# A change to a kernel

A Trainium2 kernel in raw Bass. Each change is traced through the code before it is run; then its result is given, and at the end why.

## The inputs

From the reference program:

~~~python
D_MODEL = 1024
BATCH = 1
SEQ = 256
DEPTH = 2
DEC_BATCH = 8
DEC_SEQ = 8
PAST_LEN = 1024
PAGE_SIZE = 128
H_A = 6
H_B = 6
H_C = 4
N_HEADS_TOT = H_A + H_B + H_C
D_HEAD = D_MODEL // N_HEADS_TOT
D_MIX = N_HEADS_TOT * D_HEAD
D_C = D_HEAD // 2
H_IDX = 8
D_IDX = D_HEAD
TOPK_MAX = 256
DIL_CFG = ((128, 1), (512, 4), (2048, 16))
A_WIN = 2048
N_BUCKETS = 32
MAX_DIST = 128
D_FF = 4 * D_MODEL
Q_BLOCK = 128
DN_ALPHA = (2 * DEPTH) ** 0.25
DN_BETA = (8 * DEPTH) ** -0.25
LN_EPS = 1e-5
PROJ_SIZES = (H_A * D_HEAD, H_A * D_HEAD, H_A * D_HEAD,
              H_B * D_HEAD, H_B * D_HEAD, H_B * D_HEAD,
              H_IDX * D_IDX, D_IDX, H_IDX,
              H_C * 2 * D_C, H_C * 2 * D_C, H_C * 2 * D_C)
N_IN = sum(PROJ_SIZES)
kernel_name = 'hybrid_dilated_dsa_diff_decoder'
~~~

The reference program's inputs, by name, type and shape:

~~~text
x_prompt: float32 [1, 256, 1024]
x_sample: float32 [8, 8, 1024]
cache_a_k: float32 [2, 8, 1024, 6, 64]
cache_a_v: float32 [2, 8, 1024, 6, 64]
cache_b_k: float32 [2, 80, 128, 6, 64]
cache_b_v: float32 [2, 80, 128, 6, 64]
cache_b_ik: float32 [2, 80, 128, 64]
cache_c_k: float32 [2, 80, 128, 4, 2, 32]
cache_c_v: float32 [2, 80, 128, 4, 64]
page_table: int32 [8, 8]
c_prompt: float32 [1, 1024]
c_sample: float32 [8, 1024]
rel_bias: float32 [32, 16]
w_ada_mix: float32 [2, 1024, 3072]
b_ada_mix: float32 [2, 3072]
w_in: float32 [2, 1024, 3656]
lam: float32 [2, 4, 32]
subln_g: float32 [2, 64]
w_o: float32 [2, 1024, 1024]
ln1_g: float32 [2, 1024]
ln1_b: float32 [2, 1024]
w_ada_mlp: float32 [2, 1024, 3072]
b_ada_mlp: float32 [2, 3072]
w_up: float32 [2, 1024, 4096]
w_down: float32 [2, 4096, 1024]
ln2_g: float32 [2, 1024]
ln2_b: float32 [2, 1024]
~~~

## The kernel

This version passes the check below. Parts that the changes do not touch are left out, as marked.

~~~python
import math
from contextlib import ExitStack
import numpy as np
import concourse.bass as bass
from concourse import mybir
F32 = mybir.dt.float32
BF16 = mybir.dt.bfloat16
I32 = mybir.dt.int32
ALU = mybir.AluOpType
ACT = mybir.ActivationFunctionType
AX_X = mybir.AxisListType.X
ds = bass.ds
P = 128
D = 1024
KD = D // P
DEPTH = 2
TP = 256
NB = 8
NT = 8
TS = NB * NT
T = TP + TS
PAST = 1024
L = PAST + NT
PAGE = 128
NPG = PAST // PAGE
N_PHYS = 80
HA = HB = 6
HC = 4
HI = 8
H = HA + HB + HC
DH = 64
DC = 32
FF = 4096
NCOND = 1 + NB
TOPK_P = min(256, TP // 4)
TOPK_S = min(256, L // 4)
ALPHA = (2 * DEPTH) ** 0.25
EPS = 1e-5
FAR = -1e30
TAKEN = -3e38
LAM_INIT = [0.8 - 0.6 * math.exp(-0.3 * l) for l in range(DEPTH)]
QI, QA, QB, QC, KA, KB, KC, KI, WI = 0, 4, 7, 10, 12, 15, 18, 20, 21
NZ = 22
VA, VB, VC = 0, 384, 768
ADA_T, V_T, FEAT_T, WO_T, UP_T, DOWN_T = 24, 8, 20, 8, 32, 32
RING = 4
V_AT = ADA_T
FEAT_AT = V_AT + V_T
ADA2_AT = FEAT_AT + FEAT_T
WO_AT = ADA2_AT + ADA_T
UP_AT = WO_AT + WO_T
DOWN_AT = UP_AT + UP_T
TILES = DOWN_AT + DOWN_T
AT = {"mix": 0, "v": V_AT, "feat": FEAT_AT, "mlp": ADA2_AT, "wo": WO_AT, "up": UP_AT, "down": DOWN_AT}
def some(kind, l, first, last):
    return [(kind, l, i) for i in range(first, last)]
def weave(dense, ada):
    out, taken = [], 0
    for n, d in enumerate(dense):
        upto = len(ada) // 2 * (n + 1) // len(dense) * 2
        out += [d, *ada[taken:upto]]
        taken = upto
    return out
INDEXED = [QI + i for i in range(4)]
FEATS = [QA, QA + 1, QA + 2, KA, KA + 1, KA + 2, QC, KC]
LATE = [QC + 1, KC + 1, QB, QB + 1, QB + 2, KB, KB + 1, KB + 2]
MADE = INDEXED + [KI, WI] + FEATS + LATE
MADE_AT = {m: n for n, m in enumerate(MADE)}
BESIDE = [(some("mix", 0, 16, ADA_T) if l == 0 else []) + some("mlp", l, 0, 16) for l in range(DEPTH)]
GAP = [some("mlp", l, 16, 20) for l in range(DEPTH)]
def mlp_tiles(l):
    dense = some("up", l, 0, UP_T) + some("down", l, 0, DOWN_T)
    mix = some("mix", l + 1, 0, ADA_T) if l + 1 < DEPTH else []
    return dense[:4] + weave(dense[4:8], some("mlp", l, 20, ADA_T)) + weave(dense[8:60], mix) + dense[60:]
def proj_tiles(l):
    dense = [("feat", l, m) for m in FEATS] + some("v", l, 0, V_T)
    return dense[:1] + weave(dense[1:13], BESIDE[l]) + dense[13:]
START = [2, 1]
DOTS = [{6: 2, 7: 2, 8: 3, 9: 3, 10: 3, 11: 3}, {5: 2, 6: 2, 7: 2, 8: 2, 9: 2, 10: 3, 11: 3}]
def dots_behind(l, n):
    upto = [sum(c for m, c in DOTS[l].items() if m < x) for x in (n, n + 1)]
    return range(*upto)
FIRST = some("mix", 0, 0, 16)
INDEX = [[("feat", l, m) for m in INDEXED] for l in range(DEPTH)]
PROJ = [proj_tiles(l) for l in range(DEPTH)]
MID = [[("feat", l, m) for m in LATE] for l in range(DEPTH)]
MIXOUT = [some("wo", l, 0, WO_T) for l in range(DEPTH)]
MLP = [mlp_tiles(l) for l in range(DEPTH)]
STREAM = FIRST + [t for l in range(DEPTH) for t in (*INDEX[l], *PROJ[l], *MID[l], *MIXOUT[l], *GAP[l], *MLP[l])]
PLACE = {t: n for n, t in enumerate(STREAM)}
DIST0 = L - 1
NDIST = DIST0 + P
REP = 16
G = 32
RC = 2 * G
A_W = NPG * HA * DH
ROW = 1024
K_AT, CK_AT, CV_AT, V_AT_ = 0, NPG * 384, NPG * 512, NPG * 640
SLOT = NPG * ROW
CHECKED = "every page number was checked where the indexer's keys of the first layer were loaded"
UNITS = 2 * NB
ITEMS = 16
PAGES = NPG * 16
PAIRS = NB // 2
P_ADA, P_LN, P_SUB, P_NLAM, P_COEF = 0, 48, 80, 81, 82
NPAR = 83
AT_O = [0, 1, 2, 4, 5, 6, 3, 7]
class Signal:
    def __init__(self, sem, per, depth=0, each=1):
        self.sem, self.per, self.each, self.spare = sem, per, each, depth * each
    def done(self, l, n):
        return (l * self.per + n + 1) * self.each + self.spare
    def free(self, l, n):
        return (l * self.per + n + 1) * self.each
class Unit:
    def __init__(self, n):
        self.n, self.b, self.s, self.second = n, n % NB, n % 2, n >= NB
        self.q, self.k, self.qc, self.kc = (QB, KB, QC + 1, KC + 1) if self.second else (QA, KA, QC, KC)
        self.v, self.vc = (VB, VC + P) if self.second else (VA, VC)
        self.o = 4 if self.second else 0
SLOTS = [*([n] for n in range(13)), [13, 14], [15], [ITEMS]]
def item(n):
    qt, g = n % 2, (6, 0, 1, 2, 7, 3, 4, 5)[n // 2]
    return qt, g, (P if qt == 0 else TP), (2 if g < 6 else 4)
def repeat(ap, n):
    return bass.AP(ap.tensor, ap.offset, [*[list(x) for x in ap.ap], [0, n]])
def program(nc, a, out):
    ctx = ExitStack()
    with ctx:
        def sb(name, shape, dt=F32):
            return ctx.enter_context(nc.sbuf_tensor(name, shape, dt))
        def sem(name):
            return ctx.enter_context(nc.semaphore(name))
# ... lines 134 to 160 left out
        S = sb("S", [P, 2, L])
        znew = sb("znew", [P, 2 * (TS - NT) + NT])
        ptbuf = sb("ptbuf", [P, 9 * P])
        PT = ptbuf[:, :].rearrange("p (j r) -> p j r", j=9)
# ... lines 165 to 210 left out
        dist_s = nc.dram_tensor("dist_sample", [H, REP, NDIST], F32, kind="Internal").ap()
        psf = ctx.enter_context(nc.psum_tensor("psf", [P, 8 * 512], F32))
# ... lines 213 to 304 left out
        N_FIRST = 16 * len(first)
        N_CONST = 16 * len(consts)
        N_DIST = 16 * (HA + HB + 2 * HC + P // REP)
        UNIT = [Unit(n) for n in range(UNITS)]
        def used(t):
            return PLACE[t] + 1
        def in_bank(m):
            return bank[(2, 5, 6, 7)[m]]
        def late_bank(i):
            return bank[5 if i else 3]
        def gn_bank(c):
            return bank[(4, 2)[c]]
        def v_bank(g, tt):
            return (0, 1, 5, 6)[2 * g + tt]
        def up_bank(m):
            return bank[(5, 6, 0, 1)[m] if m < 4 else 6 + m % 2]
        def wo_bank(m):
            return bank[(5, 6, 0, 1)[m % 4]]
        def mean_bank(j):
            return bank[(2, 0)[j]]
        def square_bank(j):
            return bank[(7, 1)[j]]
        def ada_group(t):
            kind, l, i = t
            return 12 * l + (6 if kind == "mlp" else 0) + i // 4
        def loaded(l, u):
            i = u.n // 2
            return (128 + 4 * PAGES) * l + (128 + PAGES * (i - 3) if u.second else 32 * (i + 1))
        @block.sync
        def _(sp):
            def load(t):
                kind, l, i = t
                n = PLACE[t]
                if n >= RING:
                    sp.wait_ge(tile_used, n - RING + 1)
                sp.dma_start(ring[:, n % RING].rearrange("p k m -> p (k m)"),
                             a["tiles"][l * TILES + AT[kind] + i]).then_inc(ld_w[n % RING], 16)
            def copy_cache(l, n):
                b, p0 = n // 4, 32 * (n % 4)
                sp.dma_start(out["cache_a"][l * NB + b, p0:p0 + 32, :],
                             a["cache_a"][l * NB + b, p0:p0 + 32, :]).then_inc(st_a, 16)
            def pages(b, why=None):
                sp.sem_inc(passed, 1)
                _, at = nc.values_load_multi_w_load_instructions(ptab[0:1, ds(b * NPG, NPG)], [mybir.EngineType.SP],
                                                                 min_val=0, max_val=N_PHYS - 1,
                                                                 skip_runtime_bounds_check_because=why)
                return at
            def load_pages(l, at, pool, w0, dst, signal):
                for j in range(NPG):
                    sp.dma_start(dst[:, j, :], pool[ds(at[j] + l * N_PHYS, 1), :, w0:w0 + dst.shape[2]]
                                 .rearrange("o p w -> (o p) w")).then_inc(signal, 16)
            def load_ik(l, b):
                load_pages(l, pages(b), a["pool_ik"], 0, ik[b], ld_ik[b])
            def load_a(l, u, half, *fours):
                for e in fours:
                    n, at = A_W // 2, (K_AT, V_AT_)[half]
                    sp.dma_start(kv[:, u.s, at + n * e:at + n * e + n],
                                 a["cache_a"][l * NB + u.b, :, half * A_W + n * e:half * A_W + n * e + n]
                                 ).then_inc((ld_k, ld_v)[half][u.s], 16)
            def load_b(l, u, at, half):
                load_pages(l, at, a["pool_bv" if half else "pool_bk"], 0, (k_in, v_in)[half][u.s], (ld_k, ld_v)[half][u.s])
            def load_c(l, u, at, half):
                load_pages(l, at, a["pool_cv" if half else "pool_ck"], P * u.second, (ck_in, cv_in)[half][u.s],
                           (ld_ck, ld_cv)[half][u.s])
# ... lines 369 to 392 left out
            for l in range(DEPTH):
# ... lines 394 to 406 left out
                for t in PROJ[l]:
                    load(t)
                    if t[0] == "mix" or t[0] == "mlp":
                        if l == 0 and d > 3 and biases < N_DIST // 16:
                            sp.wait_ge(st_dist, 16)
                            load_bias(biases)
                            load_bias(biases + 1)
                            biases += 2
                        continue
                    if l == 0 and d < 2:
                        load_ik(l, d + 2)
                    if d in (2, 3):
                        if l == 0 and d == 2:
                            sp.wait_ge(st_dist, 16)
                        load_a(l, UNIT[0], 0, d - 2)
# ... lines 422 to 440 left out
                def load_keys(u, at):
                    if u.second:
                        load_b(l, u, at, 0)
                    else:
                        load_a(l, u, 0, 0, 1)
                        load_c(l, u, at, 0)
# ... lines 447 to 449 left out
                for u in UNIT[:-2]:
                    then, after = UNIT[u.n + 2], UNIT[u.n + 3] if u.n + 3 < UNITS else None
                    at, was = pages(after.b, CHECKED) if after else None, at
                    if after:
                        sp.wait_ge(u_s.sem, u_s.done(l, u.n + 1))
                        load_keys(after, at)
                    if u.n + RING - 1 < len(MID[l]):
                        load(MID[l][u.n + RING - 1])
                    sp.wait_ge(u_o.sem, u_o.done(l, u.n))
# ... lines 459 to 469 left out
                for t in MLP[l]:
                    load(t)
                    if t[0] == "up" or t[0] == "down":
                        if d == 4:
                            sp.wait_ge(v_set.sem, v_set.done(l, 7))
# ... lines 475 to 477 left out
                        if d == 8:
                            sp.wait_ge(z_set.sem, z_set.done(l, NZ - 1))
                            sp.dma_start(out["z"][l], zT[:, KA:KI + 1, :]).then_inc(st_state, 16)
                        if d % 2 == 1 and d > 3:
                            copy_cache(l, d // 2 - 2)
                        if l + 1 < DEPTH and 8 <= d < 24 and d % 2 == 0:
                            load_ik(l + 1, d // 2 - 4)
                        d += 1
# ... lines 486 to 503 left out
            def modulate_sample(scale, add, k):
                hs = hT[:, k, TP:T].rearrange("p (b t) -> p b t", t=NT)
                pool.tensor_tensor(hs, xT[:, k, TP:T].rearrange("p (b t) -> p b t", t=NT),
                                   repeat(scale[:, k, 1:NCOND], NT), ALU.mult)
                pool.drain()
                pool.tensor_tensor(hs, hs, repeat(add[:, k, 1:NCOND], NT), ALU.add).then_inc(h_sample.sem, 1)
# ... lines 510 to 547 left out
        def _(act):
# ... lines 549 to 556 left out
            def ada_out(t):
                n = ada_group(t)
                act.wait_ge(tile_used, used(t))
                if n:
                    act.wait_ge(ada_tp, n)
                act.activation(adarow[:], bank[3], ACT.Copy).then_inc(ada_row, 1)
# ... lines 563 to 568 left out
            def pages(b, why=None):
                act.sem_inc(passed, 1)
                _, at = nc.values_load_multi_w_load_instructions(ptab[0:1, ds(b * NPG, NPG)],
                                                                 [mybir.EngineType.Activation], min_val=0, max_val=N_PHYS - 1,
                                                                 skip_runtime_bounds_check_because=why)
                return at
            def load_ik(b):
                at = pages(b)
                for j in range(NPG):
                    act.dma_start(ik[b][:, j, :], a["pool_ik"][ds(at[j], 1)].rearrange("o p w -> (o p) w")
                                  ).then_inc(ld_ik[b], 16)
# ... lines 580 to 583 left out
            for l in range(DEPTH):
                if l:
                    act.wait_ge(st_state, 48 * l)
                def feature(m, ps):
                    act.wait_ge(tile_used, used(("feat", l, m)))
                    act.activation(zT[:, m, :], ps[:, 0:T], ACT.Copy, scale=zscale[:, m:m + 1]).then_inc(z_set.sem, 1)
# ... lines 590 to 598 left out
                def dots(n):
                    w = P if n < HI else TP
                    act.wait_ge(pd_ps.sem, pd_ps.done(l, n))
                    act.wait_ge(pd_acc.sem, pd_acc.free(l, n))
                    act.activation(S[:, n % 4 // 2, 256 * (n % 2):256 * (n % 2) + w], bank[5 + n % 2][:, 0:w], ACT.Relu
                                   ).then_inc(pd_relu.sem, 1)
                def sample_dots(i):
                    act.wait_ge(sd_ps.sem, sd_ps.done(l, i))
                    act.wait_ge(sc_ps.sem, sc_ps.free(l, i))
                    act.activation(S[:, i % 2, 0:PAST], psf[:, 5 * 512:5 * 512 + PAST], ACT.Relu).then_inc(sd_relu.sem, 1)
                def beside(n):
                    d = n - START[l]
                    if 0 <= d < PAIRS:
                        sample_dots(d)
                    if d == 0:
                        act.wait_ge(sn_ps.sem, sn_ps.done(l, 0))
                        act.activation(rnew[:], bank[7][:, 128:128 + PAIRS * NT], ACT.Relu).then_inc(sn_relu.sem, 1)
                    if n == min(DOTS[l]):
                        act.wait_ge(sc_ps.sem, sc_ps.done(l, PAIRS - 1))
                    for k in dots_behind(l, n):
                        dots(k)
                def exp_unit(u):
                    act.wait_ge(u_logit.sem, u_logit.done(l, u.n))
                    act.activation(znew[:, TS - NT:TS], S[:, 0, PAST:L], ACT.Exp, bias=nmx[:, u.s, 0:1],
                                   accum_out=sm[:, u.s, 1:2])
                    act.activation(S[:, 0, 0:PAST], S[:, 0, 0:PAST], ACT.Exp, bias=nmx[:, u.s, 0:1],
                                   accum_out=sm[:, u.s, 0:1]).then_inc(u_exp.sem, 1)
                n = 0
                for t in PROJ[l]:
                    kind, _, i = t
                    if kind == "mix" or kind == "mlp":
                        if i % 4 == 3:
                            ada_out(t)
# ... lines 632 to 634 left out
                    beside(n)
                    if l == 0 and n == 0:
                        load_ik(7)
                    if kind == "v" and i == V_T - 2:
                        exp_unit(UNIT[0])
                    if kind == "v" and i % 4 == 3:
                        g = i // 4
                        act.wait_ge(tile_used, used(t))
# ... lines 643 to 647 left out
                    n += 1
                feature(LATE[0], late_bank(0))
                def load_c_keys(u, at):
                    for j in range(NPG):
                        act.dma_start(ck_in[u.s][:, j, :],
                                      a["pool_ck"][ds(at[j] + l * N_PHYS, 1), :, P:2 * P].rearrange("o p w -> (o p) w")
                                      ).then_inc(ld_ck[u.s], 16)
                def turned_unit(u):
                    act.wait_ge(u_tp.sem, u_tp.done(l, u.n))
                    act.wait_ge(u_o.sem, u_o.free(l, u.n))
                    act.activation(PT[0:TS, NPG, :], bank[2][0:TS, 256:384], ACT.Copy).then_inc(u_nset.sem, 1)
                    for e in range(2):
                        ins = act.activation(ptbuf[:, 512 * e:512 * e + 512], bank[3 + e], ACT.Copy)
                    ins.then_inc(u_tset.sem, 1)
                def exp_item(n):
                    qt, g, w, maps = item(n)
                    act.wait_ge(i_logit.sem, i_logit.done(l, n))
                    for m in range(maps):
                        v = S[:, 1, w * m:w * m + w]
                        ins = act.activation(v, v, ACT.Exp, bias=nmxi[:, m:m + 1], accum_out=smi[:, m:m + 1])
                    ins.then_inc(i_exp.sem, 1)
                def turned_item(n):
                    qt, g, w, maps = item(n)
                    act.wait_ge(i_tp.sem, i_tp.done(l, n))
                    act.wait_ge(i_o.sem, i_o.free(l, n))
                    act.activation(PTi[:, 0:2 * w], bank[7][:, 0:2 * w], ACT.Copy).then_inc(i_tset.sem, 1)
                def root(c):
                    act.wait_ge(gn_ps.sem, gn_ps.done(l, c))
                    act.activation(sq[:, c, :], gn_bank(c)[:, 0:T], ACT.Sqrt, bias=epsc[:]).then_inc(gn_std.sem, 1)
                for u in UNIT:
                    slots = SLOTS[u.n]
                    turned_unit(u)
                    if slots[0]:
                        turned_item(slots[0] - 1)
                    if u.n + 1 < UNITS:
                        exp_unit(UNIT[u.n + 1])
                    if slots[0] < ITEMS:
                        exp_item(slots[0])
                    if NB <= u.n + 3 < UNITS:
                        at = pages(UNIT[u.n + 3].b, CHECKED)
                        load_c_keys(UNIT[u.n + 3], at)
                    for k in slots[1:]:
                        turned_item(k - 1)
                        exp_item(k)
                    if u.n + 1 < len(LATE):
                        feature(LATE[u.n + 1], late_bank(u.n + 1))
                root(0)
                root(1)
                def squares(j, k):
                    act.wait_ge(res_set.sem, res_set.done(l, KD * j + k))
                    act.wait_ge(ln_acc.sem, ln_acc.free(l, (KD - 1) * j + k) if k < KD - 1
                                else ln_acc.done(l, (KD - 1) * j + k - 2))
                    act.activation(sq[:, k % 2, :], xT[:, k, :], ACT.Square).then_inc(ln_sq.sem, 1)
                def norm(j):
# ... lines 702 to 704 left out
                    act.activation(rstd[:], rstd[:], ACT.Sqrt, bias=epsc[:]).then_inc(ln_std.sem, 1)
                    if j == 0 and GAP[l]:
                        ada_out(GAP[l][3])
                    if j == 0 or l + 1 < DEPTH:
                        for k in range(KD):
                            act.wait_ge(ln_n.sem, ln_n.done(l, KD * j + k))
                            act.activation(hT[:, k, 0:TP], xT[:, k, 0:TP], ACT.Identity, scale=gain[:, k, 0:1],
                                           bias=shift[:, k, 0:1]).then_inc(h_prompt.sem, 1)
                    for k in range(KD):
                        if j == 0 or l + 1 < DEPTH:
                            act.wait_ge(h_prompt.sem, h_prompt.done(l + j, KD * (1 - j) + k))
                            act.wait_ge(h_sample.sem, h_sample.done(l + j, KD * (1 - j) + k))
# ... lines 717 to 737 left out
        def _(pe):
            for signal in (u_s, u_tp, u_o, i_tp, i_o, sc_ps):
                pe.sem_inc(signal.sem, signal.spare)
            def slot_of(t):
                n = PLACE[t]
                pe.wait_ge(ld_w[n % RING], 16 * (n // RING) + 16)
                return n % RING
            def wide(s, kk):
                return ring[:, s].rearrange("p (e b) m -> p e (b m)", e=2)[:, kk, :]
            def h_wait(l, j, k):
                pe.wait_ge(h_prompt.sem, h_prompt.done(l, KD * j + k))
                pe.wait_ge(h_sample.sem, h_sample.done(l, KD * j + k))
            def chunk(t, ps, rhs):
                s = slot_of(t)
                for k in range(KD):
                    ins = pe.matmul(ps[:, 0:T], ring[:, s, k, :], rhs[:, k, :], start=k == 0, stop=k == KD - 1)
                ins.then_inc(tile_used, 1)
            def four_by_chunks(l, j, tiles, to):
                slots = [slot_of(t) for t in tiles]
                for k in range(KD):
                    h_wait(l, j, k)
                    for m in range(4):
                        ins = pe.matmul(to(m)[:, 0:T], ring[:, slots[m], k, :], hT[:, k, :], start=k == 0,
                                        stop=k == KD - 1)
                        if k == KD - 1:
                            ins.then_inc(tile_used, 1)
            def ada_tile(t):
                n, i = ada_group(t), t[2] % 4
                if i == 0 and n:
                    pe.wait_ge(ada_row, n)
                s = slot_of(t)
                for kk in range(2):
                    c = 2 * i + kk
                    g = c % 4
                    ins = pe.matmul(bank[3][G * g:G * g + G, :], cz[:, c, :], wide(s, kk), start=c < 4, stop=c >= 4)
                ins.then_inc(tile_used, 1)
                return n if i == 3 else None
            def ada_turn(n):
                pe.wait_ge(ada_row, n + 1)
                if n:
                    pe.wait_ge(ada_set, n)
                for q in range(4):
                    ins = pe.matmul(bank[4][:, G * q:G * q + G], adarow[:, P * q:P * q + P], sumG[:], start=True,
                                    stop=True)
                ins.then_inc(ada_tp, 1)
            def sums(l, j):
                pe.wait_ge(ln_acc.sem, ln_acc.done(l, (KD - 1) * (j + 1) - 1))
                pe.matmul(mean_bank(j)[:, 0:T], onesd[:], acc[:, 0, :], start=True, stop=False)
                pe.matmul(square_bank(j)[:, 0:T], onesd[:], acc[:, 1, :], start=True, stop=False)
                pe.wait_ge(res_set.sem, res_set.done(l, KD * j + KD - 1))
                pe.matmul(mean_bank(j)[:, 0:T], onesd[:], xT[:, KD - 1, :], start=False, stop=True)
                pe.wait_ge(ln_sq.sem, ln_sq.done(l, KD * j + KD - 1))
                pe.matmul(square_bank(j)[:, 0:T], onesd[:], sq[:, (KD - 1) % 2, :], start=False, stop=True
                          ).then_inc(ln_mm.sem, 1)
            pe.wait_ge(silu_done, 1)
            for n, t in enumerate(FIRST):
                ada_tile(t)
                if n == 3:
# ... lines 796 to 799 left out
                    pe.wait_ge(sum_set, 1)
                if n >= 4 and n % 4 == 0:
                    ada_turn(n // 4 - 1)
            ada_turn(3)
            pe.wait_ge(zeroed, 2)
            for l in range(DEPTH):
# ... lines 806 to 812 left out
                def prompt_dots(n):
                    qt, h = n // HI, n % HI
                    w = P if qt == 0 else TP
                    q = slice(64 * (h % 2), 64 * (h % 2) + 64)
                    pe.wait_ge(pd_relu.sem, pd_relu.free(l, n))
                    pe.matmul(bank[5 + n % 2][:, 0:w], zT[q, QI + h // 2, P * qt:P * qt + P], zT[q, KI, 0:w],
                              start=True, stop=True).then_inc(pd_ps.sem, 1)
                def pair_dots(i):
                    for b in (2 * i, 2 * i + 1):
                        pe.wait_ge(ld_ik[b], PAGES * l + PAGES)
                    pe.wait_ge(sd_relu.sem, sd_relu.free(l, i))
                    for q in range(2):
                        for s in range(2):
                            pe.matmul(bank[5 + q][64 * s:64 * s + 64, :], qi[:, i, s, :],
                                      ik[2 * i + s][:, 4 * q:4 * q + 4, :], start=True, stop=True)
                    pe.drain()
                    pe.sem_inc(sd_ps.sem, 1)
                def pair_sums(i):
                    pe.wait_ge(sd_relu.sem, sd_relu.done(l, i))
                    for q in range(2):
                        pe.matmul(bank[2][64 * q:64 * q + 64, :], wall[:, i, :], S[:, i % 2, 512 * q:512 * q + 512],
                                  start=i == 0, stop=i == PAIRS - 1)
                    pe.matmul(bank[7][0:TS, 256:256 + NT], wall[:, i, :], rnew[:, NT * i:NT * i + NT],
                              start=i == 0, stop=i == PAIRS - 1)
                    pe.drain()
                    pe.sem_inc(sc_ps.sem, 1)
                def beside(n):
# ... lines 840 to 867 left out
                    if d == PAIRS:
                        pe.sem_inc(sc_sum.sem, 1)
                    if n == min(DOTS[l]):
                        pe.wait_ge(sd_relu.sem, sd_relu.done(l, PAIRS - 1))
                    for k in dots_behind(l, n):
                        prompt_dots(k)
                def keys_wait(u):
                    pe.wait_ge(ld_k[u.s], loaded(l, u))
                    pe.wait_ge(ld_ck[u.s], PAGES * (NB * l + u.n // 2 + 1))
                def values_wait(u):
                    pe.wait_ge(ld_v[u.s], loaded(l, u))
                    pe.wait_ge(ld_cv[u.s], PAGES * (NB * l + u.n // 2 + 1))
                def logits(u):
# ... lines 881 to 887 left out
                    for q in range(3):
                        w = 512 if q < 2 else NT
                        if q == 2 and u.n:
                            pe.wait_ge(u_nset.sem, u_nset.done(l, u.n - 1))
                        for c in range(4):
# ... lines 893 to 895 left out
                            else:
                                rhs = zT[:, u.k + c if c < 3 else u.kc, t0:t0 + NT]
                            masked = u.second and c < 3
                            ins = pe.matmul(psf[G * c:G * c + G, 512 * q:512 * q + w], qs[:, u.s, G * c:G * c + G], rhs,
                                            start=True, stop=not masked)
                            if q == 2 and not masked:
                                ins.then_inc(u_s.sem, 1)
                        if u.second:
# ... lines 904 to 908 left out
                def turn(u):
# ... lines 910 to 918 left out
                    else:
                        pe.wait_ge(z_set.sem, z_set.done(l, MADE_AT[LATE[0]]))
                    pe.sem_inc(passed, 1)
                    for j in range(NPG // 2):
# ... lines 923 to 938 left out
                def turn_out(u):
                    pe.wait_ge(u_oset.sem, u_oset.done(l, u.n))
                    pe.matmul(bank[3][:, P:P + 64], osb[:], turnO[:], start=True, stop=True).then_inc(u_ot.sem, 1)
                def item_logits(n):
                    qt, g, w, maps = item(n)
                    pe.wait_ge(i_logit.sem, i_logit.free(l, n))
                    if n < len(LATE):
                        pe.wait_ge(z_set.sem, z_set.done(l, MADE_AT[LATE[n]]))
                    for m in range(maps):
                        if m == 2:
# ... lines 949 to 954 left out
                        topk = 3 <= g < 6
                        if topk and m == 0:
                            pe.wait_ge(psel_set.sem, psel_set.done(l, 0))
                        ins = pe.matmul(dst, zT[q, cq, P * qt:P * qt + P], zT[q, ck, 0:w], start=True, stop=not topk)
                        if topk:
                            ins = pe.matmul(dst, ident16[:], psel[:, psel_at[qt]:psel_at[qt] + w], start=False, stop=True)
                        if m >= maps - 2:
                            ins.then_inc(i_s.sem, 1)
                def item_turn(n):
                    qt, g, w, maps = item(n)
                    pe.wait_ge(i_p.sem, i_p.done(l, n))
                    pe.wait_ge(i_out.sem, i_out.free(l, n))
                    for kt in range(w // P):
                        for e in range(2):
                            own = (e,) if g < 6 else (2 * e, 2 * e + 1)
                            for m in own:
                                ins = pe.matmul(bank[7][:, 2 * P * kt + P * e:2 * P * kt + P * e + P],
                                                S[:, 1, w * m + P * kt:w * m + P * kt + P], dg[:, m, :],
                                                start=m == own[0], stop=m == own[-1])
                    ins.then_inc(i_tp.sem, 1)
                def item_outputs(n):
                    qt, g, w, maps = item(n)
                    pe.wait_ge(i_tset.sem, i_tset.done(l, n))
                    for kt in range(w // P):
                        ins = pe.matmul(bank[7][:, 0:2 * P], vp[:, kt, P * g:P * g + P],
                                        PTi[:, 2 * P * kt:2 * P * kt + 2 * P], start=kt == 0, stop=kt == w // P - 1)
                    ins.then_inc(i_o.sem, 1)
                def mix_out(m, *ks):
                    s = slot_of(MIXOUT[l][m])
                    for k in ks:
                        ins = pe.matmul(wo_bank(m)[:, 0:T], ring[:, s, k, :], oT[:, AT_O[k], :], start=k == 0, stop=k == KD - 1)
                    return ins
                def head_sums(c):
                    pe.wait_ge(gn_sq.sem, gn_sq.done(l, c))
                    pe.matmul(gn_bank(c)[:, 0:T], oneshd[:], sq[:, c, :], start=True, stop=True).then_inc(gn_ps.sem, 1)
                turned, made = None, 0
                for t in PROJ[l]:
                    kind, _, i = t
                    if kind == "mix" or kind == "mlp":
                        n = ada_tile(t)
                        turned = n if n is not None else turned
                        continue
                    if kind == "feat":
# ... lines 998 to 1002 left out
                    else:
# ... lines 1004 to 1011 left out
                        for kk in range(2):
                            first, last = s + kk == 0, s == 3 and kk == 1
                            for h in range(2):
                                pe.matmul(bank[7][TS * h:TS * h + TS, 0:256], hT[:, 2 * s + kk, TP:T],
# ... lines 1016 to 1021 left out
                    made += 1
                    if turned is not None:
                        ada_turn(turned)
                        turned = None
                    if kind == "v" and i == V_T - 2:
                        logits(UNIT[0])
                chunk(MID[l][0], late_bank(0), hT)
                for u in UNIT[:-1]:
                    slots = SLOTS[u.n]
                    turn(u)
                    logits(UNIT[u.n + 1])
                    if slots[0]:
                        item_turn(slots[0] - 1)
                    item_logits(slots[0])
                    values(u)
                    if slots[0]:
                        item_outputs(slots[0] - 1)
                    if u.n + 1 < len(LATE):
                        pe.wait_ge(i_logit.sem, i_logit.done(l, slots[0]))
                        chunk(MID[l][u.n + 1], late_bank(u.n + 1), hT)
                    for k in slots[1:]:
                        item_turn(k - 1)
                        item_logits(k)
                    turn_out(u)
                    for k in slots[1:]:
                        item_outputs(k - 1)
                u = UNIT[-1]
# ... lines 1049 to 1079 left out
                for t in MLP[l][4:]:
# ... lines 1081 to 1084 left out
                    elif kind == "down":
                        m, q = i // 4, i % 4
                        if i == 0:
                            pe.wait_ge(up_set.sem, up_set.done(l, FF // P - 1))
                        if q == 0 and m >= 2:
                            pe.wait_ge(res_set.sem, res_set.done(l, KD + m - 2))
                        s = slot_of(t)
                        for k in range(KD):
                            ins = pe.matmul(bank[6 + m % 2][:, 0:T], ring[:, s, k, :], uT[:, KD * q + k, :],
                                            start=q + k == 0, stop=q == 3 and k == KD - 1)
                        ins.then_inc(tile_used, 1)
                    else:
                        n = ada_tile(t)
                        turned = n if n is not None else turned
                        continue
                    if turned is not None:
                        ada_turn(turned)
                        turned = None
                if turned is not None:
                    ada_turn(turned)
                sums(l, 1)
        @block.vector
        def _(dve):
# ... lines 1108 to 1177 left out
            def gains(l, j):
                at = P_LN + 2 * KD * j
                ada = adaT[:, 2 * l + 1, :, :] if j == 0 else adaT[:, 2 * l + 2, :, :]
                dve.tensor_tensor(gain[:], ada[:, KD:2 * KD, :], repeat(par_all[:, l, at:at + KD], NCOND), ALU.mult)
                dve.tensor_tensor(shift[:], ada[:, KD:2 * KD, :], repeat(par_all[:, l, at + KD:at + 2 * KD], NCOND),
                                  ALU.mult)
                dve.drain()
                dve.tensor_tensor(shift[:], shift[:], ada[:, 0:KD, :], ALU.add)
                dve.drain()
            def norm(l, j):
                def less_mean(*ks):
                    for k in ks:
                        dve.tensor_tensor(xT[:, k, :], xT[:, k, :], mean_bank(j)[:, 0:T], ALU.subtract)
                def scaled(*ks):
                    for k in ks:
                        dve.tensor_tensor(xT[:, k, :], xT[:, k, :], rstd[:], ALU.mult).then_inc(ln_n.sem, 1)
# ... lines 1194 to 1209 left out
            def take8():
                dve.max(m8[0:TS, 0, :], work)
                dve.drain()
                dve.match_replace(work, m8[0:TS, 0, :], work, TAKEN)
                dve.drain()
            for l in range(DEPTH):
# ... lines 1216 to 1230 left out
                        own(bank[7][q, 64:128]), own(tmask[q, :]), ALU.mult)
                ins.then_inc(wi_set.sem, 1)
                dve.drain()
                def weigh(n):
                    qt, h = n // HI, n % HI
                    w, at = (P, psel_at[0]) if qt == 0 else (TP, psel_at[1])
                    dve.wait_ge(pd_relu.sem, pd_relu.done(l, n))
                    dve.scalar_tensor_tensor(psc[:, at:at + w], S[:, n % 4 // 2, 256 * (n % 2):256 * (n % 2) + w],
                                             wiq[:, qt, h:h + 1],
                                             cmask[:, TP - w:TP] if h == 0 else psc[:, at:at + w], ALU.mult, ALU.add
                                             ).then_inc(pd_acc.sem, 1)
                    dve.drain()
                blocks = [(psel_at[0], P), (psel_at[1], TP)]
                def prompt_take8():
                    for e, (at, w) in enumerate(blocks):
                        dve.max(m8[:, e, :], psc[:, at:at + w])
                    dve.drain()
                    for e, (at, w) in enumerate(blocks):
                        dve.match_replace(psc[:, at:at + w], m8[:, e, :], psc[:, at:at + w], TAKEN)
                    dve.drain()
                def read_logits(u):
                    dve.wait_ge(u_s.sem, u_s.done(l, u.n))
                    dve.wait_ge(u_tp.sem, u_tp.free(l, u.n))
                    dve.sem_inc(passed, 1)
                    dve.tensor_tensor_reduce(out=S[:, 0, :], in0=psf[:, 0:L], in1=sbias[u.second][:], scale=1.0,
                                             scalar=-3e38, op0=ALU.add, op1=ALU.max, accum_out=mx[:, u.s, 0:1])
                    dve.drain()
                    dve.tensor_scalar(nmx[:, u.s, 0:1], mx[:, u.s, 0:1], -1.0, None, ALU.mult).then_inc(u_logit.sem, 1)
                turned, made, taken = None, 0, 0
                for t in PROJ[l]:
                    kind, _, i = t
                    if kind == "mix" or kind == "mlp":
                        turned = t if i % 4 == 3 else turned
                        continue
                    if made == START[l] + PAIRS:
                        dve.wait_ge(sc_sum.sem, sc_sum.done(l, 0))
                        for q in range(2):
                            dve.tensor_copy(work[:, 512 * q:512 * q + 512], bank[2][64 * q:64 * q + 64, :])
                        dve.tensor_tensor(work[:, PAST:L], bank[7][0:TS, 256:256 + NT], smask[:], ALU.add
                                          ).then_inc(sc_copied.sem, 1)
                        dve.drain()
                    for k in dots_behind(l, made):
                        weigh(k)
                    if turned is not None:
                        ada_add(turned)
                        turned = None
                    if kind == "v" and i == V_T - 2:
                        if l == 0:
                            dve.wait_ge(ld_dist, N_DIST)
                        read_logits(UNIT[0])
                    while taken < (made - START[l] - PAIRS) * 2:
                        take8()
                        taken += 1
                    made += 1
                def read_outputs(u):
                    dve.wait_ge(u_o.sem, u_o.done(l, u.n))
                    dve.tensor_tensor(rs[:, u.s, 0:1], sm[:, u.s, 0:1], sm[:, u.s, 1:2], ALU.add)
                    dve.drain()
                    dve.reciprocal(rs[:, u.s, 0:1], rs[:, u.s, 0:1])
                    dve.drain()
                    dve.tensor_scalar(osb[:], bank[3][:, 0:P], rs[:, u.s, 0:1], par_all[:, l, P_COEF:P_COEF + 1],
                                      ALU.mult, ALU.mult).then_inc(u_oset.sem, 1)
                def place_outputs(u):
                    dve.wait_ge(u_ot.sem, u_ot.done(l, u.n))
                    t0 = TP + NT * u.b
                    for half in range(2):
                        q = slice(64 * half, 64 * half + 64)
                        first = bank[3][q, P + NT * half:P + NT * half + NT]
                        ins = dve.tensor_copy(oT[q, u.o:u.o + 4, t0:t0 + NT],
                                              bass.AP(first.tensor, first.offset, [list(first.ap[0]), [2 * NT, 4], [1, NT]]))
                    ins.then_inc(u_out.sem, 1)
                def item_read(n):
                    qt, g, w, maps = item(n)
                    dve.wait_ge(i_s.sem, i_s.done(l, n))
                    dve.wait_ge(i_tp.sem, i_tp.free(l, n))
                    dve.sem_inc(passed, 1)
                    for m in range(maps):
                        head = 2 * g + m if g < 6 else HA + HB + 2 * (g - 6) + m // 2
                        dve.tensor_tensor_reduce(out=S[:, 1, w * m:w * m + w],
                                                 in0=bank[5 + m % 2][:, w * (m // 2):w * (m // 2) + w],
                                                 in1=pbias[:, head, TP - w:TP], scale=1.0, scalar=-3e38, op0=ALU.add,
                                                 op1=ALU.max, accum_out=mxi[:, m:m + 1])
                    dve.drain()
                    dve.tensor_scalar(nmxi[:, 0:maps], mxi[:, 0:maps], -1.0, None, ALU.mult).then_inc(i_logit.sem, 1)
                def item_scale(n):
                    qt, g, w, maps = item(n)
                    dve.wait_ge(i_exp.sem, i_exp.done(l, n))
                    dve.reciprocal(rsi[:, 0:maps], smi[:, 0:maps])
                    dve.drain()
                    for m in range(maps):
                        if g >= 6 and m % 2:
                            ins = dve.tensor_scalar(dg[:, m, :], ident[:], rsi[:, m:m + 1], par_all[:, l, P_NLAM:P_NLAM + 1],
                                                    ALU.mult, ALU.mult)
                        else:
                            ins = dve.tensor_scalar(dg[:, m, :], ident[:], rsi[:, m:m + 1], None, ALU.mult)
                    ins.then_inc(i_p.sem, 1)
                def item_out(n):
                    qt, g, w, maps = item(n)
                    dve.wait_ge(i_o.sem, i_o.done(l, n))
                    for e in range(2):
                        q = slice(64 * e, 64 * e + 64)
                        ins = dve.tensor_copy(oT[q, AT_O[g], P * qt:P * qt + P], bank[7][q, P * e:P * e + P])
                    ins.then_inc(i_out.sem, 1)
                def head_squares(c):
                    o = oT[:, 3 + 4 * c, :]
                    dve.tensor_tensor(sq[:, c, :], o, o, ALU.mult).then_inc(gn_sq.sem, 1)
                def head_norm(c):
                    o = oT[:, 3 + 4 * c, :]
                    dve.wait_ge(gn_std.sem, gn_std.done(l, c))
                    dve.reciprocal(sq[:, c, :], sq[:, c, :])
                    dve.drain()
                    dve.scalar_tensor_tensor(o, o, par_all[:, l, P_SUB:P_SUB + 1], sq[:, c, :], ALU.mult, ALU.mult
                                             ).then_inc(gn_set.sem, 1)
                early = taken
                for u in UNIT[:-1]:
                    n, slots = u.n, SLOTS[u.n]
                    read_logits(UNIT[n + 1])
                    item_read(slots[0])
                    read_outputs(u)
                    item_scale(slots[0])
                    if slots[0]:
                        item_out(slots[0] - 1)
                    for k in slots[1:]:
                        item_read(k)
                    upto = min(TOPK_S // 8, early + (TOPK_S // 8 - early) * (n + 1) // (NB - 1))
                    while taken < upto - 1:
                        take8()
                        taken += 1
                    place_outputs(u)
                    for k in slots[1:]:
                        item_scale(k)
                        item_out(k - 1)
                    while taken < upto:
                        take8()
                        taken += 1
                    if n == NB - 2:
                        dve.tensor_scalar(sel[0:TS, :], work, TAKEN / 2, FAR, ALU.is_gt, ALU.mult
                                          ).then_inc(sel_set.sem, 1)
                    if 2 <= n < 2 + TOPK_P // 8:
                        prompt_take8()
                    if n == 1 + TOPK_P // 8:
                        dve.tensor_scalar(psel[:], psc[:], TAKEN / 2, FAR, ALU.is_gt, ALU.mult).then_inc(psel_set.sem, 1)
                dve.drain()
                head_squares(0)
                read_outputs(UNIT[-1])
                item_out(ITEMS - 1)
                place_outputs(UNIT[-1])
                dve.drain()
                head_squares(1)
                gains(l, 0)
                head_norm(0)
                head_norm(1)
                if l:
                    dve.wait_ge(ln_x.sem, ln_x.done(l - 1, 2 * KD - 1))
                for m in range(KD):
                    dve.wait_ge(tile_used, used(MIXOUT[l][m]))
                    residual(l, 0, m)
                norm(l, 0)
                if GAP[l]:
                    ada_add(GAP[l][3])
                turned = None
                for t in MLP[l]:
                    kind, _, i = t
                    if kind == "up":
                        dve.wait_ge(up_relu.sem, up_relu.done(l, i))
                        dve.tensor_tensor(uT[:, i, :], sq[:, i % 2, :], sq[:, i % 2, :], ALU.mult).then_inc(up_set.sem, 1)
                    elif kind == "down":
                        if i == 3:
                            dve.wait_ge(ln_x.sem, ln_x.done(l, KD - 1))
                        if i == 4 * KD - 1 and l + 1 < DEPTH:
                            gains(l, 1)
                        if i % 4 == 3:
                            dve.wait_ge(tile_used, used(t))
                            residual(l, 1, i // 4)
                    else:
                        turned = t if i % 4 == 3 else turned
                        continue
                    if turned is not None:
                        ada_add(turned)
                        turned = None
                if turned is not None:
                    ada_add(turned)
                norm(l, 1)
def bucket(dist):
    exact, n_buckets, far = 16, 32, 128
    n = max(dist, 0)
    if n < exact:
        return n
    return min(exact + int(math.log(n / exact) / math.log(far / exact) * (n_buckets - exact)), n_buckets - 1)
def constants():
    dist = DIST0 - np.arange(NDIST)
    onehot = np.zeros((34, NDIST), np.float32)
    onehot[[bucket(d) for d in dist], np.arange(NDIST)] = 1
    held = np.zeros(NDIST)
    for win, dil in ((128, 1), (512, 4), (2048, 16)):
        held += (dist >= 0) & (dist <= win) & (dist % dil == 0)
    onehot[32] = np.where(held > 0, np.log(np.maximum(held, 1)), FAR)
    onehot[33] = np.where(dist >= 0, 0, FAR)
    relrows = np.zeros((2, H), np.float32)
    relrows[0, :HA] = 1
    relrows[1, HA:] = 1
    zscale = np.ones((P, NZ), np.float32)
    zscale[:, QI:QC] = DH ** -0.5
    zscale[:, QC:KA] = DC ** -0.5
    hd = np.arange(P) // DH
    ht = np.arange(2 * HI * NT)
    bt = np.arange(TS)
    selB = np.zeros((TS, NB, G), np.float32)
    for b in range(NB):
        for r in range(2 * NT):
            selB[b * NT + r % NT, b, r] = 1
    sumC = np.zeros((RC, 32), np.float32)
    for r in range(RC):
        sumC[r, r // 16 * NT + r % NT] = 1
    is1 = ((np.arange(P) // NT) % 2 == 1).astype(np.float32)
    p, j = np.arange(P)[:, None], np.arange(TP)[None]
    t, u = np.arange(TS)[:, None] % NT, np.arange(NT)[None]
    f, bf = np.float32, mybir.dt.np(BF16)
    return {
        "ident": np.eye(P, dtype=f), "ident16": np.eye(P).astype(bf),
        "onesd": np.full((P, P), 1 / D, f), "oneshd": ((hd[:, None] == hd[None]) / DH).astype(f),
        "zscale": zscale, "relrows": relrows, "onehot": onehot,
        "rep": (np.arange(HI)[:, None] == ht[None] // NT % HI).astype(f),
        "tmask": (ht[:, None] % NT == bt[None] % NT).astype(f),
        "selB": selB.astype(bf), "sumC": sumC, "ismap1": np.stack([is1, 1 - is1], 1),
        "cmask": np.where(P + p - j >= 0, 0, FAR).astype(f), "smask": np.where(t >= u, 0, FAR).astype(f),
    }
def kernel(**inputs):
    import concourse.bacc as bacc
    from concourse.bass_utils import run_bass_kernel_spmd
    v = {k: np.asarray(x) for k, x in inputs.items()}
    def narrow(w):
        return w.reshape(-1, KD, P, w.shape[1] // P, P).transpose(3, 0, 2, 1, 4).reshape(-1, P, KD * P)
    def wide(w):
        return w.reshape(4, 2, P, w.shape[1] // 512, 512).transpose(3, 0, 2, 1, 4).reshape(-1, P, KD * P)
    names = ("qa", "ka", "va", "qb", "kb", "vb", "qi", "ki", "wi", "qc", "kc", "vc")
    sizes = (384, 384, 384, 384, 384, 384, 512, 64, 8, 256, 256, 256)
    at = dict(zip(names, np.cumsum((0,) + sizes[:-1])))
    tiles, wki = [], []
    for l in range(DEPTH):
        part = {n: v["w_in"][l][:, at[n]:at[n] + s] for n, s in zip(names, sizes)}
        tiles += [wide(v["w_ada_mix"][l]),
                  wide(np.concatenate([part[n] for n in ("va", "vb", "vc")], 1)),
                  narrow(np.concatenate([part[n] for n in ("qi", "qa", "qb", "qc", "ka", "kb", "kc")], 1)),
                  wide(v["w_ada_mlp"][l]), narrow(v["w_o"][l]), narrow(v["w_up"][l]), narrow(v["w_down"][l])]
        w = np.concatenate([part["ki"], part["ki"], part["wi"]], 1)
        wki.append(w.reshape(KD, P, -1).transpose(1, 0, 2))
    def turned(k):
        n, _, f = k.shape
        return k.transpose(0, 2, 1).reshape(n, f // P, P, PAGE).transpose(0, 2, 1, 3).reshape(n, P, f)
    n_pool = DEPTH * N_PHYS
    ca = np.stack([turned(v["cache_a_k"].reshape(-1, P, 384)), v["cache_a_v"].reshape(-1, P, 384)])
    ki = v["cache_b_ik"].reshape(n_pool, P, DH).transpose(0, 2, 1)
    chunk = lambda x: x.reshape(x.shape[:-1] + (-1, P))
    cols = lambda x: np.moveaxis(chunk(x), -1, 0)
    params = np.concatenate([
        cols(v["b_ada_mix"]), cols(v["b_ada_mlp"]), cols(v["ln1_g"]), cols(v["ln1_b"]), cols(v["ln2_g"]),
        cols(v["ln2_b"]), np.tile(v["subln_g"], (1, 2)).T[:, :, None]], 2)
# ... lines 1489 to 1504 left out
    for name, x in arrays.items():
        x = np.ascontiguousarray(x)
        feeds[f"in_{name}"] = x
        ins[name] = nc.dram_tensor(f"in_{name}", x.shape, mybir.dt.from_np(x.dtype), kind="ExternalInput").ap()
    outs = {n: nc.dram_tensor(f"out_{n}", s, F32, kind="ExternalOutput").ap() for n, s in shapes.items()}
# ... lines 1510 to 1531 left out
~~~

## The check

Each version is built for the chip and then run in the instruction-level simulator with its race detector on. The run must end, and the outputs must be finite and agree with the reference within bounds. A version can fail by a data race, a semaphore race, a deadlock, NaN or inf, wrong values, a read of memory that it has not written, or a refusal by the build. The simulator fills memory that was never written with NaN and refuses most reads of bytes that still belong to an earlier tile. The race detector takes semaphore waits and drains, with what follows from them, as order. Queue order serves between TensorE's matmuls and transposes, except in the row-tile case below; on another engine it does not order a compute instruction's write after an earlier compute instruction's read, whatever the distance. It also counts as data races, when nothing orders them, two engines on one PSUM bank and 32-partition quadrant, reads included; two matmuls from different row tiles of one tiling mode into one bank and quadrant; and two Pool instructions in which different Q7 cores both read or both write the same 16 partitions, the cores being counted from each operand's start partition. A wait on an engine's compute instruction covers its earlier compute instructions. Most reads of SBUF or PSUM bytes last written under another tensor's name are refused, padding included.

## Change 1, to the kernel above

~~~diff
--- before.py
+++ after.py
@@ -1348,22 +1348,24 @@
                     item_read(slots[0])
                     read_outputs(u)
                     item_scale(slots[0])
-                    if slots[0]:
+                    if slots[0] and n + 1 < len(LATE):
                         item_out(slots[0] - 1)
                     for k in slots[1:]:
                         item_read(k)
-                    upto = min(TOPK_S // 8, early + (TOPK_S // 8 - early) * (n + 1) // (NB - 1))
+                    upto = min(TOPK_S // 8, early + (TOPK_S // 8 - early) * (n + 1) // (NB - 2))
                     while taken < upto - 1:
                         take8()
                         taken += 1
                     place_outputs(u)
+                    if slots[0] and n + 1 >= len(LATE):
+                        item_out(slots[0] - 1)
                     for k in slots[1:]:
                         item_scale(k)
                         item_out(k - 1)
                     while taken < upto:
                         take8()
                         taken += 1
-                    if n == NB - 2:
+                    if n == NB - 3:
                         dve.tensor_scalar(sel[0:TS, :], work, TAKEN / 2, FAR, ALU.is_gt, ALU.mult
                                           ).then_inc(sel_set.sem, 1)
                     if 2 <= n < 2 + TOPK_P // 8:
~~~

### Trace

1. Hunks, in order. (a) The early `item_out(slots[0] - 1)` gains `n + 1 < len(LATE)`; it touches bank 7, `oT`, `i_o`, `i_out`. (b) The `upto` divisor goes from NB-1 = 7 to NB-2 = 6; it touches `work`, `m8`. (c) For `n + 1 >= len(LATE)`, `item_out` is called after `place_outputs(u)`. (d) The `sel` write and its `sel_set` increment move from n == 6 to n == 5.

2. Constants. `LATE` has 8 entries, so n = 0..6 keep the early place and n = 7..14 take the late one. `SLOTS` gives [n] for n = 0..12, [13, 14] at n = 13, [15] at n = 14. `UNIT[:-1]` stops at n = 14.

3. Hunks (b) and (d): are all 32 rounds done before `sel` is formed? `TOPK_S` = min(256, 1032//4 = 258) = 256, so 32 rounds. At n = 5, `upto` = early + (32 - early)*6//6 = 32. The loop `while taken < upto: take8()` finishes before the `if n == NB - 3` line, and `take8` ends with `dve.drain()`. At n = 0 `upto` is early + (32 - early)//6, a modest share. At n = 6, min(32, ...) stays 32 and no round is added, so `work` is not altered afterwards.

4. Could the earlier `sel` write hit a reader? `sel` masks the units with `u.second`, n >= 8. The previous layer's units have ended before this loop: `read_logits(UNIT[15])` waited on `u_s` after their logits. Within the layer, `logits(UNIT[8])` is issued in PE's trip 7, later than DVE's trip 5 needs; one increment per layer remains. The mask lines in `logits` are left out, so its wait is not seen, but the producer only moves earlier.

5. Hunks (a) and (c), first late trip n = 7. DVE: `read_logits(8)`, `item_read(7)`, `read_outputs(7)`, `item_scale(7)`, `place_outputs(7)`, `item_out(6)`. `place_outputs(7)` waits `u_ot`, which PE raises in `turn_out(7)`. PE's trip 7 issues `item_turn(6)`, `item_logits(7)`, `values`, `item_outputs(6)`, then `turn_out(7)`; `slots[1:]` is empty. `turn_out` waits only `u_oset`, already raised by `read_outputs(7)`. PE's next `item_turn(7)` is in trip 8 and can wait for `item_out(6)` there. No cycle; trips 8 to 12 have the same shape.

6. Does the late read of bank 7 stay protected? `item_out(6)` reads `bank[7][q, P * e:P * e + P]`, and `item_turn(7)` overwrites bank 7 only after `pe.wait_ge(i_out.sem, i_out.free(l, n))`. The destination `oT` columns are P*qt onward, under TP, while `place_outputs` writes TP + NT*b onward: disjoint.

7. What does `i_out.free(l, 13)` need? `free` is (16l + 14) against a count that starts at `depth`; the declaration is not printed. Bank 7 is the single home of every item's transpose and output, and `item_turn`'s other wait, `i_p.done(l, 13)`, comes from `item_scale(13)`, which preceded `item_out(12)` even in the passing order. So only `i_out` could have kept `item_turn(13)` from overwriting what `item_out(12)` reads; in a race-free version the depth must be 1, and the wait needs `item_out(12)`. The Trainium skill's PSUM page names PE write against VectorE read of one bank and quadrant as a collision, so no looser depth fits the passing version.

8. Trip n = 13, `slots` = [13, 14]. PE order: `item_turn(12)`, `item_logits(13)`, `values`, `item_outputs(12)`, then for k = 14 `item_turn(13)` followed by `item_logits(14)`, and only then `turn_out(13)`. DVE's new order: `item_read(13)`, `read_outputs(13)`, `item_scale(13)`, no early `item_out` (14 < 8 is false), then `item_read(14)`, then `place_outputs(13)`, then `item_out(12)`.

9. Do these meet? `item_read(14)` begins with `dve.wait_ge(i_s.sem, i_s.done(l, 14))`, and `i_s` is raised only in `item_logits(14)`. PE reaches that after `item_turn(13)`, which waits for `item_out(12)`. DVE reaches `item_out(12)` only after `item_read(14)`. Each queue stands on the other. Even without that link, `place_outputs(13)` waits for `turn_out(13)`, behind the same `item_turn(13)`.

10. Is there another raiser? `i_s` is not among the signals PE pre-increments, and `ins.then_inc(i_out.sem, 1)` is in `item_out` alone. The old order ran `item_out(12)` before `item_read(14)`, which broke the ring. ACT at `exp_item(14)` waits on `i_logit`, behind DVE.

11. Weighing. The top-k shift is consistent and the single-slot trips proceed. Trip 13 of layer 0 closes a ring between PE and DVE on every schedule, with no race found earlier. The forecast is a deadlock.

Verdict before the run: it deadlocks (chance of passing: 3 in 100).

### Result

The version deadlocked.

~~~text
DeadlockException: Deadlock detected!
simulate(): machine quiescent with 22 timeline(s) still parked — deadlock:
  Core 0: PE waits for DVE, DVE waits for PE.
  Core 0: PE is stuck at I-11207 (Matmult, kernel.py:971): i_out (Sem181) is 13 and must be >= 14. DVE I-15732 (TensorCopy, kernel.py:1332) would add 1, but comes 10 instructions after I-15722, where DVE is stuck; 19 more instructions would add to it.
  Core 0: DVE is stuck at I-15722 (EventSemaphore, just before kernel.py:1309): i_s (Sem174) is 28 and must be >= 30. PE I-11214 (Matmult, kernel.py:960) would add 1, but comes 6 instructions after I-11207, where PE is stuck; 35 more instructions would add to it.
  Core 0: SP is stuck at I-2271 (DMACopy, kernel.py:340): tile_used (Sem139) is 68 and must be >= 69. PE I-11421 (Matmult, kernel.py:985) would add 1, but comes 179 instructions after I-11207, where PE is stuck; 227 more instructions would add to it.
  Core 0: PL is stuck at I-5961 (TensorTensor, kernel.py:506): ln_n (Sem193) is 0 and must be >= 1. DVE I-15875 (TensorTensor, kernel.py:
~~~

## Trying a fix

Steps 8 and 9 hold: PE sits in `item_turn(13)` with `i_out` at 13 of 14, and DVE sits in `item_read(14)` with `i_s` at 28 of 30. The repair must place `item_out(12)` before `item_read(14)`, only where `slots[1:]` is not empty.

~~~diff
--- before.py
+++ after.py
@@ -1349,5 +1349,5 @@
                     read_outputs(u)
                     item_scale(slots[0])
-                    if slots[0] and n + 1 < len(LATE):
+                    if slots[0] and (n + 1 < len(LATE) or slots[1:]):
                         item_out(slots[0] - 1)
                     for k in slots[1:]:
@@ -1358,5 +1358,5 @@
                         taken += 1
                     place_outputs(u)
-                    if slots[0] and n + 1 >= len(LATE):
+                    if slots[0] and n + 1 >= len(LATE) and not slots[1:]:
                         item_out(slots[0] - 1)
                     for k in slots[1:]:
~~~

Trip 13 regains the passing order, so `item_out(12)` raises `i_out` to 14 before DVE waits on `i_s`. The two conditions are complementary, so each item is still read out once. Trips 7 to 12 and 14 keep the late place; there `turn_out` needs only `u_oset`. The remaining risk is the earlier `sel` write or an unprinted wait that relied on `u_out` covering `item_out`. Both seem small, because `i_out` guards bank 7. Chance of passing: 93 in 100.

The patched version passed the check.

The pass confirms that the complementary tests cure the fault in trip 13, without added waits. The patch gives up only the late place of `item_out(12)`; trips 7 to 12 and 14 keep theirs. No printed trip of `UNIT[:-1]` besides 13 has extra slots, so no other place needs mending. The changed divisor and the earlier `sel` write were not tested alone, and the patched version was not run on a chip.

## Why change 1 failed

The deciding rule is the code's semaphore waits taken in each queue's program order: a queue cannot raise a semaphore from behind a wait that needs the other queue to move first. In the passing kernel the early `item_out`, guarded by `if slots[0]:` alone, protected these lines. A chip would hang too: the Trainium skill's page on hangs names an unsatisfiable set of semaphore waits as a cause (not run on one).

The trace in hindsight. The forecast was right, by the real cause; steps 8 and 9 decided it and hold. One detail of step 10 is off: by the printed code ACT stops before `exp_item(14)`, in `turned_item(13)`, on `i_tp` behind PE's `item_turn(13)`; the ring does not depend on it. Step 7 inferred the depth of `i_out` from race freedom, its declaration being left out; the reading of 13 after twelve `item_out` calls fits one spare, and the wait for 14 agrees with `free`. Step 4 rested on unseen mask lines in `logits`; the patched version keeps the divisor and the moved `sel` write and passes, which settles that doubt for the check, not for a chip. The second ring in step 9, through `place_outputs(13)`, follows from the code but was not reached in the failing run; the patch removes it as well.

To carry over. When a call that frees a buffer is moved behind other waits on the same queue, trace every trip, the irregular ones included (here the one with two items), and check whether the other engine needs that release before it can satisfy any of those waits.
